# A change to a kernel

A Trainium2 kernel in Tile for eight cores. Each change is traced through the code before it is run; then its result is given, and at the end why.

## The inputs

From the reference program:

~~~python
D_MODEL = 1024
BATCH = 1
SEQ = 256
DEPTH = 2
CHUNK = 64
D_FF = 2816
MIX_W = 256
N_BRANCH = 4
S5_GROUPS = 16
S5_GROUP_CH = MIX_W // S5_GROUPS
S5_STATE = 64
POOL_WINDOWS = (2, 4, 8, 16)
POOL_GROUP_CH = MIX_W // len(POOL_WINDOWS)
RW_HEAD = 64
RW_HEADS = MIX_W // RW_HEAD
RW_W_RANK = 64
RW_A_RANK = 64
RW_G_RANK = 128
RW_GN_EPS = 64e-5
CONV_W = 3
NORM_EPS = 1e-6
SPLIT_POINTS = tuple(MIX_W * i for i in range(1, 9))
IN_WIDTH = 8 * MIX_W + N_BRANCH * D_MODEL
kernel_name = 'hybrid_gated_s5_pool_rwkv7_shortconv_macaron'
~~~

The reference program's inputs, by name, type and shape, before any split over the cores:

~~~text
x: bfloat16 [1, 256, 1024]
ffn1_norm: bfloat16 [2, 1024]
ffn1_w_gate: bfloat16 [2, 1024, 2816]
ffn1_w_up: bfloat16 [2, 1024, 2816]
ffn1_w_down: bfloat16 [2, 2816, 1024]
mix_norm: bfloat16 [2, 1024]
w_in: bfloat16 [2, 1024, 6144]
s5_lambda_re: bfloat16 [2, 16, 64]
s5_lambda_im: bfloat16 [2, 16, 64]
s5_log_dt: bfloat16 [2, 16]
s5_b_re: bfloat16 [2, 16, 64, 16]
s5_b_im: bfloat16 [2, 16, 64, 16]
s5_c_re: bfloat16 [2, 16, 16, 64]
s5_c_im: bfloat16 [2, 16, 16, 64]
s5_d: bfloat16 [2, 256]
s5_w_glu: bfloat16 [2, 256, 256]
pool_w: bfloat16 [2, 4, 64, 64]
pool_scale: bfloat16 [2, 256]
rwkv_mu_rkv: bfloat16 [2, 3, 256]
rwkv_mu_wag: bfloat16 [2, 3, 1024]
rwkv_w0: bfloat16 [2, 256]
rwkv_w1: bfloat16 [2, 1024, 64]
rwkv_w2: bfloat16 [2, 64, 256]
rwkv_a0: bfloat16 [2, 256]
rwkv_a1: bfloat16 [2, 1024, 64]
rwkv_a2: bfloat16 [2, 64, 256]
rwkv_g1: bfloat16 [2, 1024, 128]
rwkv_g2: bfloat16 [2, 128, 256]
rwkv_k_k: bfloat16 [2, 256]
rwkv_k_a: bfloat16 [2, 256]
rwkv_r_k: bfloat16 [2, 4, 64]
rwkv_ln_w: bfloat16 [2, 256]
rwkv_ln_b: bfloat16 [2, 256]
conv_w: bfloat16 [2, 3, 256]
w_branch: bfloat16 [2, 4, 256, 1024]
w_out: bfloat16 [2, 1024, 1024]
ffn2_norm: bfloat16 [2, 1024]
ffn2_w_gate: bfloat16 [2, 1024, 2816]
ffn2_w_up: bfloat16 [2, 1024, 2816]
ffn2_w_down: bfloat16 [2, 2816, 1024]
final_norm: bfloat16 [1024]
~~~

## The kernel

This version passes the check below. Parts that the changes do not touch are left out, as marked.

~~~python
import math
import numpy as np
import ml_dtypes
import concourse.bass as bass
from concourse import mybir
BF = mybir.dt.bfloat16
F32 = mybir.dt.float32
ACT = mybir.ActivationFunctionType
ALU = mybir.AluOpType
MULT, ADD, SUB, MAX = ALU.mult, ALU.add, ALU.subtract, ALU.max
D, S, F, L = 1024, 256, 2816, 2
FC = F // 8
KAPPA = 0.5 * math.exp(-0.5)
BIG = 2.0 ** 40
LNBIG = 40.0 * math.log(2.0)
MAGIC = 1.5 * 2.0 ** 23
def input_shard_spec():
    c8 = ("core_a", "core_b", "hbm")
    c4 = ("core_a", "core_b")
    return {
        "rwkv_w0": (None, c4), "rwkv_a0": (None, c4), "rwkv_k_k": (None, c4), "rwkv_k_a": (None, c4),
        "rwkv_r_k": (None, c4, None), "rwkv_mu_rkv": (None, None, c4),
# ... lines 23 to 33 left out
def _const_tables():
# ... lines 35 to 50 left out
    MA = [strict, incl, incl]
# ... lines 52 to 59 left out
def kernel(tc, ins, outs):
    nc = tc.nc
    out = outs[0]
    G = [list(range(8))]
    pin = [False]
    class Ordered:
        def __init__(self, eng):
            self.eng = eng
        def __getattr__(self, name):
            f = getattr(self.eng, name)
            if not callable(f):
                return f
            def call(*a, **k):
                r = f(*a, **k)
                if pin[0] and hasattr(r, "ins"):
                    tc.keep_in_program_order(r)
                return r
            return call
    V, A, P = Ordered(nc.vector), Ordered(nc.scalar), Ordered(nc.gpsimd)
    Y = Ordered(nc.sync)
    class T:
        @staticmethod
        def matmul(*a, **k):
            return tc.keep_in_program_order(nc.tensor.matmul(*a, **k))
        @staticmethod
        def transpose(*a, **k):
            return tc.keep_in_program_order(nc.tensor.transpose(*a, **k))
# ... lines 87 to 95 left out
    with ExitStack() as es:
# ... lines 97 to 103 left out
        def ps(shape=(128, 512), dt=F32, name="ps"):
            return pp.tile(list(shape), dt, tag="ps", name=name)
        def psb(shape=(128, 512), dt=F32, name="psb"):
            return pq_.tile(list(shape), dt, tag="psb", name=name)
        def wt(shape, dt, name):
            return kp.tile(list(shape), dt, tag=ALIAS.get(name, name), name=name)
        ALIAS = {"mt0": "lp"}
        rbuf = [xp.tile([128, 2, 8, 128], BF, name=f"rbuf{i}") for i in range(2)]
        hbuf = [xp.tile([128, 8, 256], BF, name=f"hbuf{i}") for i in range(2)]
        ybuf = [[xp.tile([128, 2, 256], BF, name=f"yb{l}_{g}") for g in range(4)] for l in range(L)]
        xr = cp.tile([32, 1024], BF, name="xr")
        Y.dma_start(out=xr[:], in_=ins["x"][0])
        ct = cp.tile([128, ct_np.shape[1] - 384], BF, name="ct")
        idt = cp.tile([128, 384], BF, name="idt")
        nc.scalar.dma_start(out=idt[:], in_=ct_d[:, 0:384])
        o = [0]
        def col(n):
            o[0] += n
            return ct[:, o[0] - n:o[0]]
# ... lines 123 to 128 left out
        MA = col(384).rearrange("p (a t) -> p a t", a=3)
        gr0 = cp.tile([16, 128], BF, name="gr0")
        Y.dma_start(out=gr0[:], in_=ins["ffn1_norm"].rearrange("l (k p) -> (l k) p", p=128))
        s5p = cp.tile([128, 3, 2], BF, name="s5p")
        gr_ = cp.tile([16, 128], BF, name="gr_")
        gr2 = cp.tile([24, 128], BF, name="gr2")
        mur = cp.tile([48, 128], BF, name="mur")
        SHARED = ("gw", "la", "lb", "stk", "rkv", "glu", "s5z", "s5b")
        def src8(src, n=8):
            return src.to_broadcast([1, n])
        def hold(dst, src):
            P.tensor_copy(dst, src)
        def load_mix_a(l, src):
            w = s5w[l]
            def mt(shape, dt, name):
                tag = name if name in SHARED else f"{name}{l}"
                return mp.tile(list(shape), dt, tag=tag, name=f"{name}{l}")
            win = ins["w_in"][l].rearrange("(k p) c -> p k c", p=128)
            rkv = mt([128, 8, 256], BF, "rkv")
            raw = mp.tile([128, 8, 256], BF, tag="lraw", name="lraw")
# ... lines 149 to 169 left out
            def prep_lb(j):
                a, b = ((0, 64), (64, 128), (128, 256))[j]
                V.tensor_tensor(lb[:, :, a:b], raw[:, :, a:b], muf[:, l, j, :].unsqueeze(2).to_broadcast([128, 8, b - a]), MULT)
            def prep_la():
                V.tensor_tensor(la[:], raw[:], lb[:], SUB)
# ... lines 175 to 185 left out
            def prep_sv():
                P.tensor_copy(svf[:], svb[:, :, l])
                P.tensor_scalar(svf[:, 1:2], svf[:, 1:2], 4.0, None, MULT)
                for j in range(3):
                    P.tensor_scalar(cd[:, j, :], ident[0:32, 0:32], svf[:, 2 + j:3 + j], 4.0, MULT, MULT)
                P.tensor_scalar(cd[:, 3, :], ident[0:32, 0:32], svf[:, 0:1], None, MULT)
# ... lines 192 to 195 left out
            def prep_pv():
                V.tensor_copy(pv[0:64, 0:8], pvb[:, :, l])
                V.tensor_scalar(pv[0:64, 8:10], pv[0:64, 0:2], 0.5, None, MULT)
                V.tensor_scalar(pv[0:64, 10:11], pv[0:64, 3:4], -0.5, 1.0, MULT, ADD)
                V.tensor_scalar(pv[0:64, 11:12], pv[0:64, 3:4], 0.5, None, MULT)
                V.tensor_scalar(pv[0:64, 12:15], pv[0:64, 5:8], -1.0, 1.0, MULT, ADD)
                V.tensor_copy(pv[64:128, 0:15], pv[0:64, 0:15])
                V.tensor_scalar(brk[:], blk2[:], pv[:, 4:5], None, MULT)
# ... lines 204 to 210 left out
        def load_mix_b(l, src):
            w = s5w[l]
            def mt(shape, dt, name):
                tag = name if name in SHARED else f"{name}{l}"
                return mp.tile(list(shape), dt, tag=tag, name=f"{name}{l}")
# ... lines 216 to 233 left out
            def prep_glu():
                for q in range(2):
                    for j in range(2):
                        P.tensor_copy(glp[:, q, j, :].rearrange("p (r i) -> p r i", r=8),
                                      glu[:, q, :].rearrange("p (r j i) -> p j r i", r=8, j=2)[:, j])
# ... lines 239 to 244 left out
        def load_s5(l, w):
            def mt(shape, dt, name):
                return mp.tile(list(shape), dt, tag=f"{name}{l}", name=f"{name}{l}")
            f = mt([128, 24], F32, "s5f")
            def c(k):
                return f[:, k:k + 1]
            def prep_a():
                V.tensor_copy(f[:, 0:3], s5p[:, :, l])
                A.activation(c(3), c(2), ACT.Exp)
                V.tensor_tensor(c(4), c(0), c(3), MULT)
                A.activation(c(5), c(4), ACT.Exp)
# ... lines 256 to 275 left out
            def prep_sin():
                A.activation(c(9), c(8), ACT.Sin, scale=2 * math.pi * (1 - 1e-7))
                A.activation(c(10), c(8), ACT.Sin, scale=math.pi)
            def prep_tab():
                A.activation(cs[:], ph[:], ACT.Sin, scale=2 * math.pi * (1 - 1e-7))
                V.reciprocal(c(14), c(13))
# ... lines 282 to 304 left out
            def prep_pe():
                pt = psb([32, 2, 128], BF, "pbt")
                for j in range(2):
                    T.transpose(pt[:, j, :], zb[:, j, :], ident)
                A.copy(bt[:], pt[:])
            def prep_ct():
                pt2 = psb([128, 2, 32], BF, "pct")
                for j in range(2):
                    T.transpose(pt2[:, j, :], s5c[:, j, l, :], ident[0:32, 0:32])
                A.copy(ctt[:, 0, :], pt2[:, 0, :])
                A.activation(ctt[:, 1:3, :], pt2[:], ACT.Copy, scale=-1.0)
# ... lines 316 to 319 left out
        def load_ffn(nm, l, src=None):
            g = wp.tile([128, 8, FC], BF, tag="wg", name="wg")
            u = wp.tile([128, 8, FC], BF, tag="wu", name="wu")
            d = wp.tile([128, 3, 1024], BF, tag="wd", name="wd")
# ... lines 324 to 336 left out
        def load_up(nm, l, u):
            wu = ins[nm + "_w_up"][l].rearrange("(k p) c -> p k c", p=128)
            for h in range(2):
                Y.dma_start(out=u[:, 4 * h:4 * h + 4], in_=wu[:, 4 * h:4 * h + 4])
        def load_down(nm, l, d):
            wd = ins[nm + "_w_down"][l]
            Y.dma_start(out=d[:, 0:2, :], in_=wd[0:256].rearrange("(k p) c -> p k c", p=128))
            Y.dma_start(out=d[0:96, 2, :], in_=wd[256:352])
        ones = cp.tile([128, 128], BF, name="ones")
        V.memset(ones[:], 1.0)
        mhalf = cp.tile([128, 2], F32, name="mhalf")
        V.memset(mhalf[:], -0.5)
        cst = cp.tile([128, 4], F32, name="cst")
# ... lines 350 to 352 left out
        dum = cp.tile([1, 2], F32, name="dum")
        o1f = cp.tile([128, 128], F32, name="o1f")
        V.memset(o1f[:], 1.0)
        shp = [cp.tile([128, 129], F32, name=f"shp{j}") for j in range(2)]
        shp2 = cp.tile([64, 257], F32, name="shp2")
# ... lines 358 to 360 left out
        cz = cp.tile([32, 258], BF, name="cz")
        V.memset(cz[:, 0:2], 0.0)
        cp2 = cp.tile([128, 129], F32, name="cp2")
        V.memset(cp2[:, 0:1], 0.0)
        blk2 = cp.tile([128, 2], BF, name="blk2")
# ... lines 366 to 368 left out
        fil = cp.tile([128, 512], BF, name="fil")
        V.memset(fil[:], 0.0)
        identf = cp.tile([128, 128], F32, name="identf")
        ffw = {0: load_ffn("ffn1", 0)}
        s5b = cp.tile([128, 2, 2, 16], BF, name="s5b")
        s5c = cp.tile([32, 2, 2, 128], BF, name="s5c")
        P.memset(s5c[:], 0.0)
        svb = cp.tile([32, 5, 2], BF, name="svb")
        gnf = cp.tile([128, 56], F32, name="gnf")
        muf = cp.tile([128, 2, 3, 8], BF, name="muf")
        pvb = cp.tile([64, 8, 2], BF, name="pvb")
        lnb = cp.tile([128, 2, 2, 64], BF, name="lnb")
        pwt = cp.tile([128, 2, 256], BF, name="pwt")
        h64 = head * 64
        pvr = cp.tile([32, 64], BF, name="pvr")
# ... lines 384 to 408 left out
        def load_small():
            for j, nm in enumerate(("s5_c_re", "s5_c_im")):
                for g in range(2):
                    Y.dma_start(out=s5c[16 * g:16 * g + 16, j, :, 64 * g:64 * g + 64], in_=ins[nm][:, g].rearrange("l h p -> h l p"))
            for k, off in ((0, mine0), (32, oth0)):
                for j, n in enumerate(("ln_w", "ln_b")):
                    Y.dma_start(out=lnb[:, j, :, k:k + 32], in_=ins["rwkv_" + n][:, bass.ds(off, 32)].unsqueeze(0).to_broadcast([128, 2, 32]))
            Y.dma_start(out=pwt[:], in_=pw_d[bass.ds(head, 1), :, :].rearrange("a (b p) t -> p (a b) t", p=128))
        xt = cp.tile([128, 8, 32], F32, name="xt")
        NSEM = 1 + 6 * 3 + L * 4
        all_out = [t[:] for t in rbuf + hbuf] + [t[:] for l in range(L) for t in ybuf[l]]
        with tc.collective(replica_groups=G, shared_outs=all_out, sems=NSEM) as cc:
            si = [0]
            hi = [0]
            def nsem():
                si[0] += 1
                return cc.sems[si[0] - 1]
            def gather(dst, src):
                s = nsem()
                inc = cc.remote_dma_broadcast_einops(dst[:], src[:], remote_sem=s, repeat="R p f -> S p R f")
                cc.wait_inc(s, inc, acquire=[dst[:]])
            def warm(lhsT, n):
                wps = psb([128, 512], F32, "wps")
                for _ in range(n):
                    T.matmul(wps[:], lhsT=lhsT, rhs=fil[:], start=True, stop=True)
            def preload(func, src):
                A.activation(dum[0:1, 0:1], src, func, scale=0.0, bias=cst[0:1, 2:3])
            def norm(gi, nxt):
# ... lines 437 to 452 left out
                hn = kp.tile([128, 8, 32], BF, tag="hn", name="hn")
                V.tensor_tensor(hn[:], xg[:], rs[:].unsqueeze(1).to_broadcast([128, 8, 32]), MULT)
                return hn
            def norm_gather(gi, nxt, mid=None, nw=6):
                hn = norm(gi, nxt)
                warm(hn[:, 0:4, :].rearrange("p k s -> p (k s)"), nw)
                hb = hbuf[hi[0] % 2]
                hi[0] += 1
                s = nsem()
                inc = cc.remote_dma_broadcast_einops(hb[:], hn[:].rearrange("p k s -> p (k s)"), remote_sem=s, repeat="R p f -> S p R f")
                if mid is not None:
                    mid(hn)
                cc.wait_inc(s, inc, acquire=[hb[:]])
                return hb
            ri = [0]
            def push_reduce(mm, scale, hooks=()):
# ... lines 469 to 471 left out
                for hh in range(2):
                    pt = kp.tile([128, 8, 4, 32], BF, tag=f"part{hh}", name=f"part{hh}")
# ... lines 474 to 495 left out
            def ffn(hb, wts, hooks):
# ... lines 497 to 500 left out
                for c, wi in ((0, 0), (1, 0), (0, 1), (1, 1), (2, 0), (2, 1)):
# ... lines 502 to 506 left out
                    if wi == 0:
                        sg = kp.tile([128, 256], F32, tag=f"sg{c}", name=f"sg{c}")
# ... lines 509 to 518 left out
                def mm(b):
                    if b >= 6:
                        pd = ps([128, 256], F32, f"pd{b}")
                        for c in range(2):
                            T.matmul(pd[:], lhsT=d[:, c, 128 * b:128 * b + 128], rhs=act[:, c, :], start=(c == 0), stop=False)
                    else:
                        pd = pds[b]
                    T.matmul(pd[:], lhsT=d[0:96, 2, 128 * b:128 * b + 128], rhs=act[0:96, 2, :], start=False, stop=True)
                    return pd[:]
                push_reduce(mm, 0.5, list(hooks.get("post", ())) + [lambda: preload(ACT.Sqrt, sg[0:1, 0:1])])
            def proj(dst, wt_, c0, m, hb, last=True):
                for k in range(8):
                    T.matmul(dst, lhsT=wt_[:, k, c0:c0 + m], rhs=hb[:, :, 32 * k:32 * k + 32], start=(k == 0), stop=(last and k == 7))
            def proj_shift(dst, wt_, c0, m, hb):
                d3 = dst.rearrange("p (r s) -> p r s", r=8)
                for k in range(8):
                    T.matmul(d3[:, :, 1:32], lhsT=wt_[:, k, c0:c0 + m], rhs=hb[:, :, 32 * k:32 * k + 31], start=False, stop=False)
                    T.matmul(d3[:, 1:8, 0:1], lhsT=wt_[:, k, c0:c0 + m], rhs=hb[:, 0:7, 32 * k + 31:32 * k + 32], start=False, stop=(k == 7))
            def bcast_y(l, g, src):
                s = nsem()
                dst = ybuf[l][g]
                inc = cc.remote_dma_broadcast_einops(dst[:], src[:], remote_sem=s, repeat="R (j i) f -> S (R i) j f", sizes={"j": 2})
                cc.wait_inc(s, inc, acquire=[dst[:]])
            def mixer(l, hb, w):
                pv = w["pv"]
                def pc(j, p=slice(0, 128)):
                    return pv[p, j:j + 1]
                H = (slice(0, 64), slice(64, 128))
                TQ = (slice(0, 128), slice(128, 256))
# ... lines 548 to 550 left out
                def defer(n, fn):
                    late.append([n, fn])
                def background():
# ... lines 554 to 560 left out
                    def e_stk():
                        A.copy(stks[:], pst[:])
# ... lines 563 to 571 left out
                    def e_bus():
                        A.copy(bus[:], pbu[:])
                        P.tensor_tensor(m[0][:], bus[:, 0, :], cos, MULT)
                        P.tensor_tensor(m[1][:], bus[:, 1, :], sin, MULT)
                        P.tensor_tensor(m[0][:], m[0][:], m[1][:], ADD)
                    def e_bus2():
                        P.tensor_tensor(m[2][:], bus[:, 1, :], cos, MULT)
                        P.tensor_tensor(m[3][:], bus[:, 0, :], sin, MULT)
                        P.tensor_tensor(m[2][:], m[2][:], m[3][:], SUB)
# ... lines 581 to 585 left out
                    def s5_r():
                        V.tensor_tensor_scan(gr[:], mg, m[0][:], 0.0, MULT, ADD)
                    def s5_i():
                        V.tensor_tensor_scan(gi[:], mg, m[2][:], 0.0, MULT, ADD)
                    def s5_n():
                        for j, (a_, b_) in enumerate(((gr, cos), (gr, sin), (gi, sin), (gi, cos))):
                            P.tensor_tensor(n[j][:], a_[:], b_, MULT)
# ... lines 593 to 599 left out
                    def e_pvu():
                        A.activation(shp2[:, 1:257], pvu[0:64, :], ACT.Copy, scale=pc(7, H[0]))
                        A.copy(ubs[:], pvu[64:128, :])
                        V.scalar_tensor_tensor(vv[:], pvu[0:64, :], pc(14, H[0]), shp2[:, 0:256], MULT, ADD)
# ... lines 604 to 607 left out
                    def s5_out():
                        pys = psb([32, 256], F32, "pys")
                        T.matmul(pys[:], lhsT=w["cd"][:, 3, :], rhs=ua[:], start=True, stop=False)
                        for j, k in enumerate((0, 2, 1, 2)):
                            T.matmul(pys[:], lhsT=w["ctt"][:, k, :], rhs=n[j][:], start=False, stop=(j == 3))
                        yq = wt([32, 256], F32, "yq")
                        ga = wt([32, 256], BF, "ga")
                        def g1():
                            A.activation(yq[:], pys[:], ACT.Square, scale=math.sqrt(0.044715))
                        def g1v():
                            V.scalar_tensor_tensor(yq[:], yq[:], 1.0, pys[:], ADD, MULT)
                        def g2():
                            A.activation(yq[:], yq[:], ACT.Tanh, scale=0.7978845608028654)
                            V.scalar_tensor_tensor(ga[:], yq[:], 1.0, pys[:], ADD, MULT)
                            bcast_y(l, 0, ga[:])
                        sv["g"] = [g1, g1v, g2]
                    sv["pys"] = s5_out
                    plg = psb([128, 256], F32, "plg")
                    d3 = plg[:].rearrange("p (r s) -> p r s", r=8)
# ... lines 627 to 642 left out
                    def gate(g):
                        pgt = psb([128, 256], F32, "pgt")
                        for k in range(8):
                            T.matmul(pgt[:], lhsT=w["gw"][:, k, 128 * g:128 * g + 128], rhs=hb[:, :, 32 * k:32 * k + 32], start=(k == 0), stop=(k == 7))
                            yield
                        defer(3, lambda: A.activation(gth[:, g, :], pgt[:], ACT.Tanh, scale=0.5))
# ... lines 649 to 659 left out
                    def e_yd():
                        V.tensor_tensor(yd[:], pcv[:], stks[64:96, :], MULT)
                        bcast_y(l, 3, yd[:])
# ... lines 663 to 676 left out
                    def e_yb():
                        A.activation(yb[:], pyb[:], ACT.Copy, scale=svf[:, 1:2])
                        bcast_y(l, 1, yb[:])
# ... lines 680 to 693 left out
                def conv_in():
                    V.tensor_tensor(cz[:, 2:258], sv["pst"][96:128, :], sv["stks"][32:64, :], MULT)
                bg = background()
                def fill(n):
                    for _ in range(n):
                        end = next(bg, "end") == "end"
                        for e in list(late):
                            e[0] -= 1
                            if e[0] <= 0:
                                late.remove(e)
                                e[1]()
                        if end and not late:
                            break
                prk = ps([128, 256], F32, "prk")
                plw = ps([128, 256], F32, "plw")
                def lerp(j, src, dt):
                    s_ = shp[j]
                    z = wt([128, 128], dt, f"rkvs{j}")
                    A.activation(s_[H[0], 1:129], src[:, 0:128], ACT.Copy, scale=pc(5 + j, H[0]))
                    A.activation(s_[H[1], 0:129], src[:, 127:256], ACT.Copy, scale=pc(5 + j, H[0]))
                    def fin():
                        for q in range(2):
                            V.scalar_tensor_tensor(z[H[q], :], src[:, TQ[q]], pc(12 + j, H[0]), s_[H[q], 0:128], MULT, ADD)
                    return z, fin
                lw = wt([128, 256], BF, "lw")
                def f_plw():
                    proj(plw[:], w["la"], 0, 128, hb, last=False)
                    proj_shift(plw[:], w["lb"], 0, 128, hb)
                def f_lw():
                    A.activation(lw[0:64], plw[0:64], ACT.Tanh)
                    A.copy(lw[64:128], plw[64:128])
# ... lines 725 to 731 left out
                f_lw()
                fill(3)
                psn = psb([128, 2], F32, "psn")
                T.matmul(psn[:], lhsT=k2[:], rhs=blk2[:], start=True, stop=True)
                n2 = wt([128, 2], F32, "n2")
                V.tensor_scalar(n2[:], psn[:], 1e-24, -2.0, MAX, MULT)
                r2 = wt([128, 2], F32, "r2")
                V.reciprocal(r2[:], n2[:])
                rb2 = wt([128, 2, 64], F32, "rb2")
                V.tensor_copy(rb2[:], r2[:].unsqueeze(2).to_broadcast([128, 2, 64]))
                pz = [ps([128, 128], F32, f"pz{j}") for j in range(2)]
                for j in range(2):
                    for q in range(2):
                        T.matmul(pz[j][H[q], :], lhsT=w["l2"][H[j], :], rhs=lw[H[j], TQ[q]], start=True, stop=True)
                thw = wt([128, 128], F32, "thw")
                A.activation(thw[:], pz[0][:], ACT.Tanh, scale=0.5, bias=pc(8))
                V.tensor_tensor_scan(cp2[:, 1:129], thw[:], o1f[:], 0.0, ADD, ADD)
                fill(2)
                pr2 = ps([128, 128], F32, "pr2b")
                T.matmul(pr2[:], lhsT=rb2[:].rearrange("p q c -> p (q c)"), rhs=identf[:], start=True, stop=True)
                fill(3)
                tha = wt([128, 128], F32, "tha")
                A.activation(tha[:], pz[1][:], ACT.Tanh, scale=0.5, bias=pc(9))
                b1 = wt([128, 128], F32, "b1")
                V.scalar_tensor_tensor(b1[:], tha[:], 1.0, kk_[:], ADD, MULT)
                bb = wt([128, 128], F32, "bbv")
                V.scalar_tensor_tensor(bb[:], b1[:], pc(2), pr2[:], MULT, MULT)
                ep = wt([128, 129], F32, "ep")
                en = wt([128, 128], F32, "en")
                A.activation(ep[:], cp2[:], ACT.Exp, scale=-KAPPA)
                A.activation(en[:], cp2[:, 1:129], ACT.Exp, scale=KAPPA, bias=cst[:, 1:2])
                sv["e_ua"]()
                w["ct"]()
                AR = wt([128, 2, 128], BF, "AR")
                Bt = wt([128, 128], BF, "Bt")
                Kt = wt([128, 128], BF, "Kt")
                Bt2 = wt([128, 128], BF, "Bt2")
                Kt2 = wt([128, 128], BF, "Kt2")
                V.scalar_tensor_tensor(AR[:, 0, :], kk_[:], pc(2), ep[:, 0:128], MULT, MULT)
                V.tensor_tensor(Bt[:], bb[:], en[:], MULT)
                fr()
                V.tensor_tensor(AR[:, 1, :], rr[:], ep[:, 1:129], MULT)
                kf = wt([128, 128], F32, "kf")
                A.activation(kf[:], tha[:], ACT.Identity, scale=pc(11), bias=pc(10))
                sv["e_stk"]()
                pN = []
                for q in range(2):
                    p_ = ps([128, 2, 128], F32, f"pN{q}")
                    T.matmul(p_[:, 0, :], lhsT=Bt[H[q]], rhs=AR[H[q], 0, :], start=True, stop=True)
                    T.matmul(p_[:, 1, :], lhsT=AR[H[q], 0, :], rhs=Bt[H[q]], start=True, stop=True)
                    pN.append(p_)
                fill(6)
                sv["e_bus"][0]()
                QQ = []
                for q in range(2):
                    t_ = wt([128, 2, 128], BF, f"QQ{q}")
                    V.tensor_tensor(t_[:], pN[q][:], m8tn, MULT)
                    QQ.append((t_[:, 1, :], t_[:, 0, :]))
                NTd = wt([128, 2, 128], BF, "NTd")
                for q in range(2):
                    V.tensor_tensor(NTd[:, q, :], pN[q][:, 0, :], strict, MULT)
                NL = {}
                def lvl(i, eng=V):
                    t_ = wt([128, 2, 128], BF, f"NL{i}")
                    eng.tensor_tensor(t_[:], NTd[:], lvm[i].unsqueeze(1).to_broadcast([128, 2, 128]), MULT)
                    NL[i] = t_
                lvl(0)
                k32 = wt([128, 128], F32, "k32")
                P.tensor_tensor(k32[:], kk_[:], kf[:], MULT)
                P.tensor_tensor(Kt[:], k32[:], en[:], MULT)
                sv["e_bus"][1]()
                def ar(q):
                    return AR[H[q]].rearrange("p a t -> p (a t)")
                def ev(q, dst, src):
                    if q == 0:
                        V.tensor_copy(dst, src)
                    else:
                        A.copy(dst, src)
                N2, Yq, N4, XX = [None] * 2, [None] * 2, [None] * 2, [None] * 2
                fill(4)
                for q in range(2):
                    n, nt = QQ[q]
                    pq = ps([128, 2, 128], F32, f"pq{q}")
                    T.matmul(pq[:, 0, :], lhsT=nt, rhs=n, start=True, stop=True)
                    T.matmul(pq[:, 1, :], lhsT=n, rhs=nt, start=True, stop=True)
                    N2[q] = wt([128, 2, 128], BF, f"N2{q}")
                    ev(q, N2[q][:], pq[:])
                conv_in()
                lvl(1)
                A128 = wt([128, 128], BF, "A128")
                V.tensor_tensor(A128[:], pN[1][:, 1, :], l128n, MULT)
                dcy = ep[0:64, 128:129]
                A.activation(Bt2[H[1]], Bt[H[0]], ACT.Copy, scale=dcy)
                sv["e_pvu"]()
                fill(3)
                for q in range(2):
                    n, nt = QQ[q]
                    py = ps([128, 2, 128], F32, f"py{q}")
                    T.matmul(py[:, 0, :], lhsT=ident, rhs=ident, start=True, stop=False)
                    T.matmul(py[:, 0, :], lhsT=nt, rhs=ident, start=False, stop=False)
                    T.matmul(py[:, 0, :], lhsT=ident, rhs=N2[q][:, 0, :], start=False, stop=False)
                    T.matmul(py[:, 0, :], lhsT=nt, rhs=N2[q][:, 0, :], start=False, stop=True)
                    T.matmul(py[:, 1, :], lhsT=ident, rhs=ident, start=True, stop=False)
                    T.matmul(py[:, 1, :], lhsT=n, rhs=ident, start=False, stop=False)
                    T.matmul(py[:, 1, :], lhsT=ident, rhs=N2[q][:, 1, :], start=False, stop=False)
                    T.matmul(py[:, 1, :], lhsT=N2[q][:, 0, :], rhs=nt, start=False, stop=True)
                    p4 = ps([128, 128], F32, f"p4{q}")
                    T.matmul(p4[:], lhsT=N2[q][:, 0, :], rhs=N2[q][:, 1, :], start=True, stop=True)
                    Yq[q] = wt([128, 2, 128], BF, f"Y{q}")
                    ev(q, Yq[q][:], py[:])
                    N4[q] = wt([128, 128], BF, f"N4{q}")
                    ev(q, N4[q][:], p4[:])
                sv["s5"][0]()
                fill(2)
                def merge(q, X, Pm, nm, need_x=True):
                    first = Pm is None
                    px = ps([128, 2, 128], F32, f"px{q}")
                    Xn = wt([128, 2, 128], BF, nm)
                    if need_x:
                        T.matmul(px[:, 0, :], lhsT=ident, rhs=X[:, 0, :], start=True, stop=False)
                        T.matmul(px[:, 0, :], lhsT=N4[q][:] if first else X[:, 1, :], rhs=X[:, 0, :] if first else Pm, start=False, stop=True)
                    T.matmul(px[:, 1, :], lhsT=ident, rhs=X[:, 1, :], start=True, stop=False)
                    T.matmul(px[:, 1, :], lhsT=X[:, 0, :] if first else Pm, rhs=N4[q][:] if first else X[:, 1, :], start=False, stop=True)
                    if need_x:
                        ev(q, Xn[:], px[:])
                    else:
                        ev(q, Xn[:, 1, :], px[:, 1, :])
                    return Xn
                for q in range(2):
                    XX[q] = merge(q, Yq[q], None, f"Xa{q}")
                fill(4)
                rk = wt([128, 128], BF, "rk")
                A.activation(Kt2[H[1]], Kt[H[0]], ACT.Copy, scale=dcy)
                def pairs_a():
                    p_ = psb([128, 3, 128], F32, "pka")
                    T.matmul(p_[:, 0:2, :], lhsT=Kt[H[0]], rhs=ar(0), start=True, stop=True)
                    T.matmul(p_[:, 2, :], lhsT=Bt[H[0]], rhs=AR[H[0], 1, :], start=True, stop=True)
                    t_ = wt([128, 3, 128], BF, "SA")
                    sv["SA"] = t_
                    sv["e_SA"] = lambda: V.tensor_tensor(t_[:], p_[:], MA, MULT)
                def pairs_b():
                    p_ = psb([128, 3, 128], F32, "pkb")
                    T.matmul(p_[:, 0:2, :], lhsT=Kt[H[1]], rhs=ar(1), start=True, stop=True)
                    T.matmul(p_[:, 2, :], lhsT=Bt[H[1]], rhs=AR[H[1], 1, :], start=True, stop=True)
                    t_ = wt([128, 3, 128], BF, "SB")
                    sv["SB"] = t_
                    sv["e_SB"] = lambda: V.tensor_tensor(t_[:], p_[:], MA, MULT)
                def pairs_c():
                    p_ = psb([128, 4, 128], F32, "pkc")
                    T.matmul(p_[:, 0:2, :], lhsT=Kt2[H[1]], rhs=ar(1), start=True, stop=True)
                    T.matmul(p_[:, 2, :], lhsT=Bt2[H[1]], rhs=AR[H[1], 1, :], start=True, stop=True)
                    T.matmul(p_[:, 3, :], lhsT=AR[H[1], 0, :], rhs=Bt2[H[1]], start=True, stop=True)
                    t_ = wt([128, 4, 128], BF, "SC")
                    sv["SC"] = t_
                    sv["e_SC"] = lambda: A.activation(t_[:], p_[:], ACT.Copy, scale=BIG)
                def rhs():
                    vt, SA, SB, SC = sv["vt"], sv["SA"], sv["SB"], sv["SC"]
                    p_ = ps([128, 2, 64], F32, "prhs")
                    T.matmul(p_[:, 0, :], lhsT=SA[:, 0, :], rhs=vt[:, 0, :], start=True, stop=True)
                    T.matmul(p_[:, 1, :], lhsT=SC[:, 0, :], rhs=vt[:, 0, :], start=True, stop=False)
                    T.matmul(p_[:, 1, :], lhsT=SB[:, 0, :], rhs=vt[:, 1, :], start=False, stop=True)
                    R = wt([128, 2, 64], BF, "RR")
                    A.copy(R[:], p_[:])
                    sv["R"] = R
                def bonus():
                    pbo = psb([128, 2], F32, "pbo")
                    T.matmul(pbo[:], lhsT=rk[:], rhs=w["brk"][:], start=True, stop=True)
                    bon = wt([128, 2], F32, "bon")
                    A.copy(bon[:], pbo[:])
                    bv = wt([128, 2, 64], F32, "bv")
                    vt = sv["vt"]
                    for q in range(2):
                        V.scalar_tensor_tensor(bv[:, q, :], vt[:, q, :], bon[:, q:q + 1], lnb[:, 1, l, :], MULT, ADD)
                    sv["bv"] = bv
                def bonus_g():
                    gsb, bv = sv["gsb"], sv["bv"]
                    pgb = wt([128, 2, 64], F32, "pgb")
                    lgw = wt([128, 2, 64], F32, "lgw")
                    P.tensor_tensor(lgw[:], gsb[:], lnb[:, 0, l, :].unsqueeze(1).to_broadcast([128, 2, 64]), MULT)
                    P.tensor_tensor(pgb[:], gsb[:], bv[:], MULT)
                    sv["pgb"], sv["lgw"] = pgb, lgw
                wb = w["wb"]
                wo = w["wo"]
                tmp = [wt([128, 256], F32, f"mt{j}") for j in (0, 1, 3)]
                m3 = wt([128, 256], BF, "m3")
                m2 = wt([128, 256], BF, "m2")
                def branch(g, dst, srcs, pool=psb):
                    pb = pool([128, 256], F32, "pbr")
                    for i, src in enumerate(srcs):
                        for q in range(2):
                            T.matmul(pb[:], lhsT=wb[:, g, q, :], rhs=src[:, q, :], start=(i + q == 0), stop=(i == len(srcs) - 1 and q == 1))
                    V.scalar_tensor_tensor(dst, gth[:, g, :], 1.0, pb[:], ADD, MULT)
                for i in range(3):
                    Pms = []
                    for q in range(2):
                        pm = ps([128, 128], F32, f"pm{q}")
                        T.matmul(pm[:], lhsT=NL[i][:, q, :], rhs=XX[q][:, 0, :], start=True, stop=True)
                        Pm = wt([128, 128], BF, f"Pm{q}{i % 2}")
                        ev(q, Pm[:], pm[:])
                        Pms.append(Pm)
                    if i == 1:
                        sv["e_SA"]()
                        sv["e_SC"]()
                    if i == 2:
                        sv["e_SB"]()
                        rhs()
                    fill(2)
                    for q in range(2):
                        XX[q] = merge(q, XX[q], Pms[q][:], f"X{'ba'[i % 2]}{q}", need_x=(i < 2))
                    if i == 0:
                        sv["s5"][1]()
                        sv["s5"][2]()
                        P.tensor_tensor(rk[:], rr[:], k32[:], MULT)
                        lvl(3, P)
                        w["prep_glu"]()
                        fill(2)
                        pairs_a()
                        pairs_c()
                    if i == 1:
                        lvl(2)
                        pairs_b()
                    fill(3)
                SA, SB, SC, R, vt = sv["SA"], sv["SB"], sv["SC"], sv["R"], sv["vt"]
                XT = [XX[q][:, 1, :] for q in range(2)]
                Ys, Us = [], []
                pys0 = ps([128, 64], F32, "pys0")
                T.matmul(pys0[:], lhsT=XT[0], rhs=R[:, 0, :], start=True, stop=True)
                pys1 = ps([128, 192], F32, "pys1")
                T.matmul(pys1[:, 0:64], lhsT=XT[1], rhs=R[:, 1, :], start=True, stop=True)
                T.matmul(pys1[:, 64:192], lhsT=XT[1], rhs=SC[:, 3, :], start=True, stop=True)
                for q, p_ in ((0, pys0), (1, pys1)):
                    y_ = wt([128, 64 + 128 * q], BF, f"Ys{q}")
                    ev(q, y_[:], p_[:])
                    Ys.append(y_)
                ph_ = ps([128, 128], F32, "phh")
                T.matmul(ph_[:], lhsT=ident, rhs=ident, start=True, stop=False)
                T.matmul(ph_[:], lhsT=A128[:], rhs=XT[1], start=False, stop=True)
                IH = wt([128, 128], BF, "IH")
                V.tensor_copy(IH[:], ph_[:])
                sv["pys"]()
                sv["g"][0]()
                Pm_ = []
                for q in range(2):
                    pm = ps([128, 64], F32, f"pms{q}")
                    T.matmul(pm[:], lhsT=NL[3][:, q, :], rhs=Ys[q][:, 0:64], start=True, stop=True)
                    Pm = wt([128, 64], BF, f"Ps{q}")
                    ev(q, Pm[:], pm[:])
                    Pm_.append(Pm)
                sv["g"][1]()
                fill(2)
                pwt_ = ps([128, 128], F32, "pwt_")
                T.matmul(pwt_[:], lhsT=Ys[1][:, 64:192], rhs=IH[:], start=True, stop=True)
                for q in range(2):
                    pu = ps([128, 64], F32, f"pu{q}")
                    T.matmul(pu[:], lhsT=ident, rhs=Ys[q][:, 0:64], start=True, stop=False)
                    T.matmul(pu[:], lhsT=XT[q], rhs=Pm_[q][:], start=False, stop=True)
                    u_ = wt([128, 64], BF, f"Us{q}")
                    ev(q, u_[:], pu[:])
                    Us.append(u_)
                WT = wt([128, 128], BF, "WT")
                A.copy(WT[:], pwt_[:])
                fill(3)
                U1 = Us[0]
                po = [ps([128, 64], F32, f"po{q}") for q in range(2)]
                T.matmul(po[0][:], lhsT=SA[:, 1, :], rhs=vt[:, 0, :], start=True, stop=False)
                T.matmul(po[0][:], lhsT=SA[:, 2, :], rhs=U1[:], start=False, stop=True)
                pu2 = ps([128, 64], F32, "pu2")
                T.matmul(pu2[:], lhsT=ident, rhs=Us[1][:], start=True, stop=False)
                T.matmul(pu2[:], lhsT=WT[:], rhs=U1[:], start=False, stop=True)
                U2 = wt([128, 64], BF, "U2")
                V.tensor_copy(U2[:], pu2[:])
                sv["g"][2]()
                bonus()
                bonus_g()
                T.matmul(po[1][:], lhsT=SC[:, 1, :], rhs=vt[:, 0, :], start=True, stop=False)
                T.matmul(po[1][:], lhsT=SB[:, 1, :], rhs=vt[:, 1, :], start=False, stop=False)
                T.matmul(po[1][:], lhsT=SC[:, 2, :], rhs=U1[:], start=False, stop=False)
                T.matmul(po[1][:], lhsT=SB[:, 2, :], rhs=U2[:], start=False, stop=True)
                yc = wt([32, 256], BF, "yc")
                pgb, lgw = sv["pgb"], sv["lgw"]
                bag = wt([128, 2, V.BN_AGGR_DIM], F32, "bag")
                for q in range(2):
                    bst = wt([128, V.BN_STATS_DIM], F32, f"bst{q}")
                    V.bn_stats(bst[:], po[q][:])
                    V.bn_aggr(bag[:, q, :], bst[:])
                V.tensor_scalar(bag[:, :, 1], bag[:, :, 1], 64e-5, None, ADD)
                rv = wt([128, 2], F32, "rv")
                P.tensor_tensor(rv[:], bag[:, :, 1], mhalf[:], ALU.pow)
                y1s = []
                for q in range(2):
                    y1 = wt([128, 64], F32, f"y1{q}")
                    V.scalar_tensor_tensor(y1[:], po[q][:], bag[:, q, 0:1], lgw[:, q, :], SUB, MULT)
                    y1s.append(y1)
                fill(5)
                branch(3, tmp[2][:], (ybuf[l][3],))
                fill(8)
                pgl = psb([128, 2, 256], F32, "pgl")
                ga8 = ybuf[l][0]
                for j in range(2):
                    for q in range(2):
                        T.matmul(pgl[:, j, :], lhsT=w["glu"][:, q, j, :], rhs=ga8[:, q, :], start=(q == 0), stop=(q == 1))
                tg = wt([128, 2, 256], F32, "tg")
                A.activation(tg[:], pgl[:], ACT.Tanh, scale=0.25)
                ya = wt([128, 2, 256], BF, "ya")
                P.tensor_tensor(ya[:, 0], tg[:, 0], ga8[:, 0], MULT)
                fill(3)
                pyt = [ps([32, 128], BF, f"pyt{q}") for q in range(2)]
                for q in range(2):
                    yt = wt([128, 64], BF, f"yt{q}")
                    V.scalar_tensor_tensor(yt[:], y1s[q][:], rv[:, q:q + 1], pgb[:, q, :], MULT, ADD)
                    T.transpose(pyt[q][:], yt[:, 0:32], ident)
                V.tensor_copy(yc[:, 0:128], pyt[0][:])
                V.tensor_copy(yc[:, 128:256], pyt[1][:])
                bcast_y(l, 2, yc[:])
                V.tensor_tensor(ya[:, 1], tg[:, 1], ga8[:, 1], MULT)
                branch(1, tmp[1][:], (ybuf[l][1],), ps)
                V.tensor_tensor(tmp[1][:], tmp[1][:], tmp[2][:], ADD)
                fill(5)
                branch(0, tmp[0][:], (ya, ga8), ps)
                fill(1000)
                preload(ACT.Sqrt, gth[0:1, 2, 0:1])
                V.tensor_tensor(m3[:], tmp[0][:], tmp[1][:], ADD)
                def m3_part(b):
                    pd = (ps if b not in (3, 4, 5) else psb)([128, 256], F32, f"pd{b}")
                    T.matmul(pd[:], lhsT=wo[:, 128 * b:128 * b + 128], rhs=m3[:], start=True, stop=False)
                    return pd
                branch(2, m2[:], (ybuf[l][2],), ps)
                pds = [m3_part(b) for b in range(6)]
                def mm(b):
                    pd = pds[b] if b < 6 else m3_part(b)
                    T.matmul(pd[:], lhsT=wo[:, 128 * b:128 * b + 128], rhs=m2[:], start=False, stop=True)
                    return pd[:]
                push_reduce(mm, 0.125)
            pin[0] = True
            preload(ACT.Sqrt, cst[0:1, 2:3])
            pxt = ps([128, 8, 32], BF, "pxt")
            for k in range(8):
                T.transpose(pxt[:, k, :], xr[:, 128 * k:128 * k + 128], ident[0:32, 0:32])
            V.tensor_copy(xt[:], pxt[:])
            pg0 = psb([128, 16], BF, "pg0")
            T.transpose(pg0[:], gr0[:], ident[0:16, 0:16])
            V.tensor_copy(gnf[:, 0:16], pg0[:])
            V.tensor_copy(identf[:], ident)
            ff = [("ffn1", 0), ("ffn2", 0), ("ffn1", 1), ("ffn2", 1)]
            GI = {(0, 0): 0, (0, 1): 8, (1, 0): 16, (1, 1): 24, (2, 0): 32, (2, 1): 40}
            def up0(hn):
                hold(ffw[0][1][0:1, 0:8:4, 0], src8(hn[0:1, 0, 0:1], 2))
                hold(ffw[0][2][0:1, 0:3:2, 0], src8(hn[0:1, 0, 0:1], 2))
                load_up("ffn1", 0, ffw[0][1])
                load_down("ffn1", 0, ffw[0][2])
            hb = norm_gather(GI[0, 0], ACT.Exp, up0, 5)
            s5w = [{}, {}]
            for l in range(L):
                load_s5(l, s5w[l])
                s5w[l]["s5a"]()
            preload(ACT.Silu, s5w[1]["mag"][0:1])
            def rows():
                pmu = ps([128, 48], BF, "pmu")
                T.transpose(pmu[:], mur[:], ident[0:48, 0:48])
                V.tensor_copy(muf[:].rearrange("p l j k -> p (l j k)"), pmu[:])
                pgt_ = ps([128, 16], BF, "pgn")
                T.transpose(pgt_[:], gr_[0:16, :], ident[0:16, 0:16])
                V.tensor_copy(gnf[:, 16:32], pgt_[:])
            def rows2():
                ppv = ps([64, 32], BF, "ppv")
                T.transpose(ppv[:], pvr[:], ident[0:32, 0:32])
                V.tensor_copy(pvb[:].rearrange("p j l -> p (j l)"), ppv[:, 0:16])
                V.tensor_copy(svb[:].rearrange("p j l -> p (j l)"), ppv[0:32, 16:26])
                pgt2 = ps([128, 24], BF, "pgn2")
                T.transpose(pgt2[:], gr2[:], ident[0:24, 0:24])
                V.tensor_copy(gnf[:, 32:56], pgt2[:])
            def h1(hb):
                return hb[0:1, 0, 0:1]
            for l in range(L):
                w = s5w[l]
                p1, psin, ptab, p2, ppe = w["s5"]
                if l > 0:
                    hb = norm_gather(GI[0, l], ACT.Silu)
                    load_mix_a(1, h1(hb))
                    p1()
                    lora = w["lora"]
                    ffn(hb, ffw[2 * l], {1: [psin, lora[0], lora[1]], 2: [ptab, p2], "post": [lora[2], lora[3], w["prep_pv"], w["prep_sv"]]})
                else:
                    load_mix_a(0, h1(hb))
                    Y.dma_start(out=ct[:], in_=ct_d[:, 384:])
                    p1()
                    lora = w["lora"]
                    ffn(hb, ffw[0], {1: [psin], "post": [ptab, p2, rows, lora[0]]})
                    lora[1]()
                hb = norm_gather(GI[1, l], ACT.Exp)
                ppe()
                if l == 0:
                    lora[2]()
                    lora[3]()
                    rows2()
                    w["prep_pv"]()
                    w["prep_sv"]()
                load_mix_b(l, h1(hb))
                j = 2 * l + 1
                ffw[j] = load_ffn(*ff[j], h1(hb))
                mixer(l, hb, w)
                hb = norm_gather(GI[2, l], ACT.Silu)
                if l == 0:
                    ffw[2] = load_ffn(*ff[2], h1(hb))
                ffn(hb, ffw[2 * l + 1], {})
            hn = norm(48, None)
            pof = ps([128, 2, 128], BF, "pof")
            for k in range(2):
                T.transpose(pof[:, k, :], hn[:, 4 * k:4 * k + 4, :].rearrange("p k s -> p (k s)"), ident)
            on = wt([128, 256], BF, "on")
            V.tensor_copy(on[:], pof[:].rearrange("p a b -> p (a b)"))
            gather(hbuf[hi[0] % 2], on)
            hb = hbuf[hi[0] % 2]
        ov = out[0].rearrange("(r s) (b a c) -> a b s r c", r=8, b=2, a=4)
        for a in range(4):
            for b in range(2):
                nc.sync.dma_start(out=ov[a, b], in_=hb[32 * a:32 * a + 32, :, 128 * b:128 * b + 128])
~~~

## The check

Each version is built for the chip and then run in the instruction-level simulator with its race detector on. The run must end, and the outputs must be finite and agree with the reference within bounds. A version can fail by a data race, a semaphore race, a deadlock, NaN or inf, wrong values, a read of memory that it has not written, or a refusal by the build. The simulator fills memory that was never written with NaN and refuses most reads of bytes that still belong to an earlier tile. Tile gives a tile its slot at its first write; tiles of one tag take their slots in the order in which the code first writes them, while other ready work may be reordered; a deadlock over slots is found when the kernel is built.

## Change 1, to the kernel above

~~~diff
--- before.py
+++ after.py
@@ -934,10 +934,11 @@
                         sv["e_SC"]()
                     if i == 2:
                         sv["e_SB"]()
-                        rhs()
                     fill(2)
                     for q in range(2):
                         XX[q] = merge(q, XX[q], Pms[q][:], f"X{'ba'[i % 2]}{q}", need_x=(i < 2))
+                    if i == 2:
+                        rhs()
                     if i == 0:
                         sv["s5"][1]()
                         sv["s5"][2]()
@@ -968,8 +969,6 @@
                 T.matmul(ph_[:], lhsT=A128[:], rhs=XT[1], start=False, stop=True)
                 IH = wt([128, 128], BF, "IH")
                 V.tensor_copy(IH[:], ph_[:])
-                sv["pys"]()
-                sv["g"][0]()
                 Pm_ = []
                 for q in range(2):
                     pm = ps([128, 64], F32, f"pms{q}")
@@ -977,8 +976,7 @@
                     Pm = wt([128, 64], BF, f"Ps{q}")
                     ev(q, Pm[:], pm[:])
                     Pm_.append(Pm)
-                sv["g"][1]()
-                fill(2)
+                sv["pys"]()
                 pwt_ = ps([128, 128], F32, "pwt_")
                 T.matmul(pwt_[:], lhsT=Ys[1][:, 64:192], rhs=IH[:], start=True, stop=True)
                 for q in range(2):
@@ -990,7 +988,9 @@
                     Us.append(u_)
                 WT = wt([128, 128], BF, "WT")
                 A.copy(WT[:], pwt_[:])
-                fill(3)
+                sv["g"][0]()
+                sv["g"][1]()
+                fill(5)
                 U1 = Us[0]
                 po = [ps([128, 64], F32, f"po{q}") for q in range(2)]
                 T.matmul(po[0][:], lhsT=SA[:, 1, :], rhs=vt[:, 0, :], start=True, stop=False)
~~~

### Trace

1. The diff, hunk by hunk.
 - Hunk 1: in the `for i in range(3)` loop, at i == 2, `rhs()` moves from before `fill(2)` to after the two `merge` calls. It touches `prhs` (pool tag "ps"), `RR`, and reads of `SA`, `SB`, `SC`, `vt`.
 - Hunk 2: `sv["pys"]()` and `sv["g"][0]()` leave their place after `IH`.
 - Hunk 3: `sv["g"][1]()` and `fill(2)` go; `sv["pys"]()` arrives after the `Pm_` loop. It touches psb tile `pys`, then `yq` and `ga`.
 - Hunk 4: `fill(3)` becomes g[0], g[1], `fill(5)`, after the `WT` copy.

2. Does `rhs` still find its operands? Trip 0 emits `pairs_a` and `pairs_c`. Trip 1 emits `e_SA`, `e_SC`, then `pairs_b`. Trip 2 emits `e_SB` before `fill(2)`. So SA, SB and SC are written before the new place. `sv["vt"]` was needed two fill steps earlier in the old code; moving later can only leave it set. The lines filling `vt` are left out. Nothing printed after them rewrites `vt` before `bonus`, and the two fill steps crossed could only recycle it if its tag were reused, which no printed line does.

3. Is R ready for its readers? `SA, SB, SC, R, vt = ...sv["R"]...` stands after the loop, and trip 2 now sets `sv["R"]` after its merges, still inside the loop. The first reader is `T.matmul(pys0[:], lhsT=XT[0], rhs=R[:, 0, :]`. `A.copy(R[:], p_[:])` is written earlier. Closed.

4. Can the "ps" slots jam? Old trip 2 order: pm0, pm1, prhs, px0, px1. New: pm0, pm1, px0, px1, prhs. Each px has its `ev` directly after its matmuls, and prhs has its `A.copy` directly after its own. With PE, V and A pinned in program order, the next first write, pys0, waits only on readers already emitted. ACT reads px1 and then prhs, matching PE's order. At i == 2, `need_x=False` leaves `px[:, 0, :]` unwritten, and only `px[:, 1, :]` is copied; XT reads only index 1. No cycle.

5. Does the psb sequence change around `pys`? Between the old and new place of `sv["pys"]()` only ps tiles are allocated (pms0, pms1) and no fill runs. Thus the background generator and the `late` list are in the same state at `s5_out`: after the trip-2 `fill(3)`. Whichever psb tile must be released for `pys` has the same readers emitted or deferred as before. Afterwards old code ran 2 + 3 = 5 generator steps before g[2]; new code runs 5. A `defer(3, ...)` entry counts down at the same step numbers. The order of psb first writes is therefore unchanged.

6. Does any fill now precede a reader of `pys` that used to precede it? g[0] and g[1] were before `fill(2)`; they are before `fill(5)`. g[2] stays after `U2`, following all five steps. So `pys` is held across the same psb allocations. The partly omitted background does not alter this count.

7. Cross-engine cycle test. PE: pm0, pm1, pys matmuls, pwt_, pu0, pu1, fill matmuls. ACT: Ps1 copy, Us1 copy, WT copy, Square. VectorE: Ps0, Us0, then g1v. The copies wait on PE work already issued; pwt_ waits on `IH` and `Ys[1]`; pwt_, pu0 and pu1 are live together as before. Nothing PE needs up to `fill(5)` depends on g[0] or g[1], and the later `pys` reads wait on finished accumulation. No loop of waits.

8. Are names and data in `s5_out` sound? `sv["g"]` is set inside `s5_out`, which still runs before g[0]. `n[j]` comes from `s5_n`, run at trip 0; `ua` from `e_ua`, much earlier. `pys` starts with start=True and closes at j == 3 with no other group in its own tile. The Trainium skill's PSUM page warns that a second first_mm in the same bank × quadrant clears the first group's bits; `pwt_` and `pu` are tiles of the other open PSUM pool, live together with `pys`, so they have other banks. `yq` passes Square, g1v, Tanh in that order. Operands stay on PE, ACT and VectorE; Gpsimd gains no PSUM read.

9. Collective order: `bcast_y(l, 0, ga[:])` in g[2] stays after five fill steps, so any `bcast_y` from background draws the same `nsem()` index as before, on all cores. The semaphore order is unchanged.

10. Weighing: no fault followed. The riskiest access is `pys` held over `fill(5)`; it closes because the removed `fill(2)` plus `fill(3)` are the same five steps between g[1] and g[2]. The moved `rhs` closes on `R` being read only after the loop. The forecast is that the version passes, with the omitted pool sizes as the remaining doubt.

Verdict before the run: it passes the check (chance of passing: 93 in 100).

### Result

The version passed the check.

## Why change 1 passed

A near version read memory that it had not written, or went out of bounds:

~~~text
concourse.bass_interp.WorkerFailure: Worker process crashed during simulation: 1 (exit code 1), 2 (exit code 1), 3 (exit code 1), 4 (exit code 1), 5 (exit code 1), 6 (exit code 1), 7 (exit code 1), 8 (exit code 1)
Worker 1 raised RuntimeError: Attempt to read data for sbuf tensor gsb_1059 (id: 196) accessed memory that's uninitialized
(The other workers' errors are in this exception's `raised`, and on stderr.)
~~~

From that version to this one:

~~~diff
--- before.py
+++ after.py
@@ -991,5 +991,5 @@
                 sv["g"][0]()
                 sv["g"][1]()
-                fill(3)
+                fill(5)
                 U1 = Us[0]
                 po = [ps([128, 64], F32, f"po{q}") for q in range(2)]
~~~

The fragile place is `bonus_g()`. It takes `gsb` from `sv["gsb"]` and issues two Pool reads of it, for `lgw` and `pgb`, with no `fill` between `po[0]` and that call. The lines that write `gsb` are left out. The near run shows, though, that the write depends on how far `fill` has driven `background()` and the `late` list.

The passing kernel had `fill(2)` after `sv["g"][1]()` and `fill(3)` after the `WT` copy: five steps before `bonus_g()`. Change 1 deletes the first and writes `fill(5)` in place of the second. That is again five, so the same work has been issued when `gsb` is read.

The near version deletes `fill(2)` but keeps `fill(3)`, two steps fewer, and nothing else differs. Its message names `gsb_1059` as uninitialized. The read is likely the one for `lgw`, which is written first; the message does not name the instruction. `sv["gsb"]` did exist by then, so a tile had been made but its bytes were not written.

The rule comes from the code and the message: the write of a tile must be issued before its read, and here the number of `fill` steps decides that. The moved `rhs()` is sound because `SA`, `SB` and `SC` are evicted earlier and `R` is first read after the loop.

On a chip. No chip run of this version is shown, and a pass in the simulator leaves that open.

The trace in hindsight. The forecast was right. Steps 5 and 6 decided it: 2 + 3 steps before, 5 after, with deferred entries counting down at the same step numbers. That covers the real risk, but the trace spent the count on psb slots and broadcast order and never named `gsb` or its reads in `bonus_g`.

No step's conclusion is false. Step 5 does say that only `ps` tiles are allocated between the two places of `sv["pys"]()`, which is not exact: the `Pm_` loop also takes `Ps0` and `Ps1` through `wt`. Those are SBUF tiles under tags of their own, so the psb order that the step argues for is not affected.

Step 2 on `vt`, and step 8 on `n[j]` and `ua`, rested on left-out lines. The doubt about omitted pool sizes in step 10 is settled for this build and simulation by the pass.

To carry over. When a change moves or merges `fill` calls that drive a background generator, add up the steps before each foreground read of a tile the background writes, `gsb` here, and check that the total has not dropped.
